# A change to a kernel

A Trainium2 kernel in raw Bass for eight cores. Each change is traced through the code before it is run; then its result is given, and at the end why.

## The inputs

From the reference program:

~~~python
D_MODEL = 2048
BATCH = 4
SEQ = 2048
DEPTH = 1
D_MIX = D_MODEL
D_RET = D_MIX // 2
D_S5 = D_MIX - D_RET
RET_HEADS = 4
RET_HEAD_DIM = D_RET // RET_HEADS
RET_CHUNK = 128
S5_GROUP = 16
S5_GROUPS = D_S5 // S5_GROUP
S5_STATE = 64
S5_DT_MIN = 0.001
S5_DT_MAX = 0.1
D_FF = -(-8 * D_MODEL // (3 * 256)) * 256
N_PROJ = 4 * D_RET + D_S5
ROPE_BASE = 10000.0
EPS = 1e-6
def setup_inputs(seed: int = 0) -> dict:
    key = jax.random.key(seed)
    ks = jax.random.split(key, 24)
    f32 = jnp.float32
    def nrm(k, shape, scale):
        return jax.random.normal(k, shape, f32) * scale
    n_idx = jnp.arange(S5_STATE, dtype=f32)
    x = nrm(ks[0], (BATCH, SEQ, D_MODEL), 1.0)
    c = nrm(ks[1], (BATCH, D_MODEL), 1.0)
    w_ada = nrm(ks[2], (DEPTH, D_MODEL, 6 * D_MODEL), D_MODEL ** -0.5)
    b_ada = nrm(ks[3], (DEPTH, 6 * D_MODEL), 0.01)
    norm1_w = 1.0 + nrm(ks[4], (DEPTH, D_MODEL), 0.02)
    w_in = nrm(ks[5], (DEPTH, D_MODEL, N_PROJ), D_MODEL ** -0.5)
    ret_norm_w = 1.0 + nrm(ks[6], (DEPTH, D_RET), 0.02)
    s5_a_re = -0.5 + nrm(ks[7], (DEPTH, S5_GROUPS, S5_STATE), 0.01)
    s5_a_im = math.pi * n_idx + nrm(ks[8], (DEPTH, S5_GROUPS, S5_STATE), 0.01)
    s5_log_step = jax.random.uniform(ks[9], (DEPTH, S5_GROUPS), f32,
                                     math.log(S5_DT_MIN), math.log(S5_DT_MAX))
    s5_b_re = nrm(ks[10], (DEPTH, S5_GROUPS, S5_STATE, S5_GROUP), (2 * S5_GROUP) ** -0.5)
    s5_b_im = nrm(ks[11], (DEPTH, S5_GROUPS, S5_STATE, S5_GROUP), (2 * S5_GROUP) ** -0.5)
    s5_c_re = nrm(ks[12], (DEPTH, S5_GROUPS, S5_GROUP, S5_STATE), 0.5)
    s5_c_im = nrm(ks[13], (DEPTH, S5_GROUPS, S5_GROUP, S5_STATE), 0.5)
    s5_d = nrm(ks[14], (DEPTH, S5_GROUPS, S5_GROUP), 1.0)
    w_glu = nrm(ks[15], (DEPTH, D_S5, D_S5), D_S5 ** -0.5)
    b_glu = nrm(ks[16], (DEPTH, D_S5), 0.01)
    w_out = nrm(ks[17], (DEPTH, D_MIX, D_MODEL), D_MIX ** -0.5)
    norm2_w = 1.0 + nrm(ks[18], (DEPTH, D_MODEL), 0.02)
    w_gate_up = nrm(ks[19], (DEPTH, D_MODEL, 2 * D_FF), D_MODEL ** -0.5)
    w_down = nrm(ks[20], (DEPTH, D_FF, D_MODEL), D_FF ** -0.5)
    final_norm_w = 1.0 + nrm(ks[21], (D_MODEL,), 0.02)
    return {'x': x, 'c': c, 'w_ada': w_ada, 'b_ada': b_ada, 'norm1_w': norm1_w,
            'w_in': w_in, 'ret_norm_w': ret_norm_w,
            's5_a_re': s5_a_re, 's5_a_im': s5_a_im, 's5_log_step': s5_log_step,
            's5_b_re': s5_b_re, 's5_b_im': s5_b_im, 's5_c_re': s5_c_re, 's5_c_im': s5_c_im,
            's5_d': s5_d, 'w_glu': w_glu, 'b_glu': b_glu, 'w_out': w_out,
            'norm2_w': norm2_w, 'w_gate_up': w_gate_up, 'w_down': w_down,
            'final_norm_w': final_norm_w}
~~~

## The kernel

This version passes the check below. Parts that the changes do not touch are left out, as marked.

~~~python
import collections
import numpy as np
import concourse.bass as bass
import concourse.mybir as mybir
from concourse.bass_utils import run_bass_kernel_spmd
F32 = mybir.dt.float32
BF16 = mybir.dt.bfloat16
AF = mybir.ActivationFunctionType
ALU = mybir.AluOpType
AX = mybir.AxisListType
D = 2048
NT = 1024
# ... lines 13 to 27 left out
def declare(nc):
    d = Names()
    def din(name, shape):
        return nc.dram_tensor(name, list(shape), F32, kind="ExternalInput").ap()
    d.xm = din("xm", [NT, D]); d.xp = din("xp", [NP, D])
    d.tab = din("tab", [128, 360])
    d.w_ada = din("w_ada", [24, 128, 8192]); d.b_ada = din("b_ada", [1, 6 * D]); d.fnw = din("fnw", [1, D])
    d.w_u = din("w_u", [2, 128, 8192]); d.w_kv = din("w_kv", [4, 128, 8192])
    d.w_qk = din("w_qk", [4, 128, 8192]); d.w_vg = din("w_vg", [4, 128, 8192])
    d.lam = din("lam", [128, 640]); d.bc = din("bc", [128, 2048])
# ... lines 38 to 40 left out
    d.ident = din("ident", [128, 128])
# ... lines 42 to 45 left out
    d.out = nc.dram_tensor("out", [NT, D], F32, kind="ExternalOutput").ap()
    d.w1s = nc.dram_tensor("w1s", [8, 128, 1024], BF16, kind="Internal").ap()
    d.cls = nc.dram_tensor("cls", [8, 128, 2, 4, 144], BF16, kind="Internal").ap()
    d.ks = nc.dram_tensor("ks", [8, 16, 8, 128], BF16, kind="Internal").ap()
    return d
class Map:
    def __init__(self, nc, base):
        self.nc, self.at = nc, base
    def __call__(self, name, shape, dt=F32):
        n = int(np.prod(shape[1:])) * (2 if dt == BF16 else 4)
        off = self.at
        self.at = off + -(-n // 32) * 32
        assert self.at <= 229344, (name, self.at)
        return self.nc.alloc_sbuf_tensor_at(name, list(shape), dt, offset=off)
def place(nc):
    t = Names()
    m = Map(nc, 16512)
    t.identb = m("identb", [128, 128], BF16)
# ... lines 64 to 66 left out
    fixb = m.at
    t.tab = m("tab_sb", [128, 360])
    t.tri = t.tab[:, 0:128]; t.pmask = t.tab[:, 128:136]
    t.n1w = t.tab[:, 136:152]; t.n2w = t.tab[:, 152:168]; t.badaT = t.tab[:, 168:264]; t.rnw = t.tab[:, 264:272]; t.bglu = t.tab[:, 272:280]
    t.kscale = t.tab[:, 280:312]; t.vdecay = t.tab[:, 312:344]; t.cT = t.tab[:, 344:360]
# ... lines 72 to 76 left out
    t.crep_at = m.at
    t.crep = m("crep", [128, 16, 128], BF16)
    zone = m.at
    t.hp = m("hp", [128, 16, NP], BF16); t.hm = m("hm", [128, 16, NT], BF16)
    ring = m.at
    t.ring = [m(f"ring{i}", [128, 8192], BF16) for i in range(3)]
    x = m.at
    t.utok = m("utok", [128, 2, 32, 128], BF16)
    t.w1 = [m(f"w1_{i}", [128, 4, 2, 128], BF16) for i in range(2)]
    t.cl = [m(f"cl_{i}", [128, 2, 4, 128], BF16) for i in range(2)]
    t.T = [m(f"T_{i}", [128, 8, 128], BF16) for i in range(2)]
    y = m.at
    m = Map(nc, x)
    t.xs = [m(f"xs{i}", [128, D]) for i in range(2)]; t.xn = [m(f"xn{i}", [128, D], BF16) for i in range(2)]
    t.junk = m("junk", [128, D], BF16)
    assert m.at <= y
    m = Map(nc, y)
    t.lam = m("s5_lam", [128, 640])
    t.Are, t.Aim, t.dtt = t.lam[:, 0:32], t.lam[:, 32:64], t.lam[:, 64:96]
    t.E = t.lam[:, 96:640].rearrange("p (a b) -> p a b", b=32)
    t.ar, t.ph, t.cre, t.cim, t.tA, t.tB, t.tC, t.tD = [m("s5_" + n, [128, 32]) for n in "ar ph cre cim tA tB tC tD".split()]
    vb = m.at
    t.eA, t.eF, t.mag, t.PWre, t.PWim = [m("s5_" + n, [128, 17, 32]) for n in "eA eF mag PWre PWim".split()]
    t.bc = m("s5_bc", [128, 2048])
# ... lines 101 to 116 stand in the diff
    t.vb = [m(f"vb{i}", [128, 4, 8, 16]) for i in range(2)]
    m = Map(nc, y)
    t.ustage = Map(nc, y + 8192)("ustage", [128, 32, 128], BF16)
    t.ssmg = m("ssmg", [128, 8, NT], BF16); t.stateb = m("stateb", [128, 4, 512], BF16)
    heads = m.at
    t.iota = m("iota_sb", [128, 256])
    t.cosp = m("cosp_sb", [128, 8, 128]); t.sinp = m("sinp_sb", [128, 8, 128])
    t.cosC = [m(f"cosC{i}", [128, 256]) for i in range(3)]; t.sinC = [m(f"sinC{i}", [128, 256]) for i in range(3)]
    t.frac = m("frac", [128, 256]); t.fabs = m("fabs", [128, 256]); t.prod = m("prod", [128, 256]); t.turn = m("turn", [128, 256])
    t.m1 = m("m1", [128, 2, 256]); t.m2 = m("m2", [128, 2, 256]); t.w = m("w_s5", [128, 2, 256]); t.r = m("r_s5", [128, 2, 256])
    t.m3 = m("m3", [128, 2, 128]); t.m4 = m("m4", [128, 2, 128])
    t.sp = [m(f"sprev{i}", [128, 2, 128], BF16) for i in range(2)]
    t.ub = [m(f"ub{i}", [128, 2, 256], BF16) for i in range(3)]
    t.ra = m("ra", [128, 2, 128]); t.rb = m("rb", [128, 2, 128])
    t.kp = [m(f"kp{i}", [128, 2, 128], BF16) for i in range(3)]; t.vp = [m(f"vp{i}", [128, 256], BF16) for i in range(3)]
    t.gy = m("gy", [128, 8, 8, 16], BF16)
    m = Map(nc, y)
    t.mixT = m("mixT", [128, 8, NT], BF16)
    m = Map(nc, heads)
    t.g1bc = m("g1bc", [128, D]); t.g2bc = m("g2bc", [128, D])
# ... lines 137 to 139 left out
    t.bst = m("bst", [128, 8, 6]); t.mv = m("mv", [128, 8, 2]); t.rsd = m("rsd", [128, 8])
    m = Map(nc, x)
# ... lines 142 to 144 left out
    assert m.at <= y
    m = Map(nc, zone)
# ... lines 147 to 150 left out
    assert m.at <= zone + 32768
    m = Map(nc, zone)
    t.xres = m("xres", [128, 8, D])
# ... lines 154 to 156 left out
def place_ffn(nc, t, fixb, ring, x, y, heads):
    wo = [ring + 16384 * (SLOT["WO", i] % 3) for i in range(3)]
    tail = Map(nc, heads + 16384)
    t.h2T = [tail(f"h2T{i}", [128, NT], BF16) for i in range(12)]
    crep = Map(nc, t.crep_at)
    t.h2T += [crep(f"h2T{i}", [128, NT], BF16) for i in range(12, 14)]
    m = Map(nc, wo[1])
# ... lines 164 to 166 left out
    m = Map(nc, wo[0])
    t.wgu += [m(f"wgu{i}", [128, 2, 16, 128], BF16) for i in range(1, 3)]
    m = Map(nc, wo[2])
    t.act = [m(f"act{i}", [128, NT], BF16) for i in range(8)]
    m = Map(nc, heads)
    t.act += [m(f"act{i}", [128, NT], BF16) for i in range(8, 12)]
    m = Map(nc, x + 16384)
    t.dw = [m(f"dw{i}", [128, 512]) for i in range(2)]
    t.xn2 = [m(f"xn2_{i}", [128, D], BF16) for i in range(2)]
    assert m.at <= y
    m = Map(nc, x + 18432)
    t.sgb = [m(f"sgb{i}", [128, 512], BF16) for i in range(2)]
    t.act += [m(f"act{i}", [128, NT], BF16) for i in range(12, 16)]
    m = Map(nc, y + 18432)
    t.act.append(m("act16", [128, NT], BF16))
    assert m.at <= heads
    m = Map(nc, fixb)
    t.act.append(m("act17", [128, NT], BF16))
    assert m.at <= t.crep_at
    wd = [Map(nc, x), Map(nc, y)]
    t.wd = [m(f"wd{i}", [128, 18, 512], BF16) for i, m in enumerate(wd)]
    wl = [Map(nc, x), Map(nc, y)]
    t.wl = [wl[i % 2](f"wl{i}", [128, 8, 512], BF16) for i in range(4)]
    m = Map(nc, heads + 16384)
    t.fnw = m("fnw_sb", [128, D]); t.ob = [m(f"ob{i}", [128, D]) for i in range(2)]
    m = Map(nc, y + 16384)
    t.junk2 = m("junk2", [128, D], BF16)
# ... lines 194 to 200 stand in the diff
    "pe_kv krot kp vp vdec pe_st st "
    "pe_qk rot rot_out pe_vg vg pe_sc scv sca pe_out gst gmv gsr grs yn rtok pe_rt mix "
    "pe_glu sgl ms "
    "pe_wo wm xo n2_sq n2_sr n2_rs n2_xn n2_tr n2_h n2_hv mod2 "
    "pe_gu sl act dmul pe_dn xd fsq fsr frs fob"
).split()
class Sems(collections.namedtuple("Sems", SEM_NAMES)):
    pass
def semaphores(nc):
# ... lines 210 to 216 stand in the diff
class Chain:
    def __init__(self, eng, sem):
        self.eng, self.sem, self.n = eng, sem, 0
    def __call__(self, ins):
        self.n += 1
        ins.then_inc(self.sem, 1)
    def sync(self):
        if self.n:
            self.eng.wait_ge(self.sem, self.n)
def consumed(s, q):
    kind, i = RING[q]
    if kind == "A":
        return s.pe_ada, i + 1
    if kind == "U":
        return s.pe_u, 16 * (i + 1)
    if kind == "KV":
        return s.pe_kv, 8 * (i + 1)
    if kind == "QK":
# ... lines 235 to 240 left out
def landed(e, s, kind, i):
    q = SLOT[kind, i]
    e.wait_ge(s.d_ring[q % 3], 16 * (q // 3 + 1))
# ... lines 244 to 256 left out
def proj_free(e, s, r):
    if r < 3:
        return
    kind, i = PROJ[r - 3]
    if kind == "U":
        e.wait_ge(s.u, i + 1)
    elif kind == "KV":
        e.wait_ge(s.vp, i + 1)
        e.wait_ge(s.krot, 2 * i + 2)
    elif kind == "QK":
        e.wait_ge(s.rot, 2 * i + 2)
    elif kind == "VG":
        e.wait_ge(s.vg, 2 * i + 2)
    elif kind == "GLU":
        e.wait_ge(s.sgl, i + 1)
    elif kind == "A":
        e.wait_ge(s.ada, i + 1)
    else:
        e.wait_ge(s.wm, i + 1)
def bank_bf(t, i):
    return t.b[i][:].bitcast(BF16)
# ... lines 278 to 291 stand in the diff
    elif j % 2:
        e.wait_ge(s.n1_hv, (j - 16) // 2 + 1)
    else:
        e.wait_ge(s.n1_h, 16 + (j - 16) // 2 + 1)
def kv(*tiles):
    return [("KV", i) for i in tiles]
STEPS = (run("A", 8, 1) + kv(0, 1, 3, 4, 6, 7, 9, 10) + run("U", 16, 14),
         run("U", 31, 1) + kv(12, 13, 14, 16, 17, 18, 20, 21, 22, 24, 25, 26, 28, 29, 30, 31) + run("A", 12, 1) + run("QK", 0, 5))
STEP = {PLACE[tile]: (half, n - 1) for half, tiles in enumerate(STEPS) for n, tile in enumerate(tiles)}
def s5_slot(r):
    return STEP.get(r, (None, None))
LOADS = {("U", 15): (11, 12), ("KV", 7): (13, 14), ("U", 31): (16,), ("KV", 15): (15, 17), ("KV", 23): (19, 18), ("KV", 31): (20, 21)}
PIECES = [(b, 128 * b, min(512, 1024 - 128 * b)) for b in range(8)] + [(b, 128 * b + 512, 512 - 128 * b) for b in range(4)]
POFF = [sum(1024 - 128 * x for x in range(b)) for b in range(8)]
def ffn_tile(i):
    part = 0
    while i >= 4 * PARTS[part] + 32:
        i -= 4 * PARTS[part] + 32
        part += 1
    return part, i
def ffn_index(part, j):
    return sum(4 * n + 32 for n in PARTS[:part]) + j
def down_tile(part, q):
    return (q // 4, q % 4) if part == 2 else (q % 8, q // 8)
def strided(x):
# ... lines 317 to 328 stand in the diff
    for cc in range(8):
        store(cc)
    stored(e, s)
    def mats(cc):
        i = cc % 2
        if cc >= 2:
            e.wait_ge(s.pe_S, 4 * (cc - 1))
        else:
            e.wait_ge(s.tz, 2)
        e.dma_start(out=t.w1[i][:], in_=d.w1s[cc].rearrange("p (a r n) -> p a r n", a=4, r=2)).then_inc(s.d_w1[i], 16)
        if cc >= 2:
            e.wait_ge(s.pe_y, 4 * (cc - 1))
        e.dma_start(out=t.cl[i][:], in_=d.cls[cc, :, :, :, 0:128]).then_inc(s.d_ct[i], 16)
        for k in range(8):
            e.dma_start(out=t.T[i][16 * k:16 * k + 16, :, 0:(k + 1) * 16], in_=d.ks[cc, :, :, (7 - k) * 16:128]).then_inc(s.d_ct[i], 16)
    mats(0); mats(1)
    e.dma_start(out=t.iota[:], in_=d.iota[:]).then_inc(s.d_iota, 16)
    for x, y in ((t.cosp, d.cosp), (t.sinp, d.sinp)):
        e.dma_start(out=x[:].rearrange("p a b -> p (a b)"), in_=y[:]).then_inc(s.d_rp, 16)
    for cc in range(2, 8):
        if cc == 5:
            e.wait_ge(s.pe_trp, 16)
            e.wait_ge(s.u, 24)
            e.dma_start(out=t.utok[:, 0], in_=t.ustage[:]).then_inc(s.d_us, 16)
# ... lines 353 to 360 left out
    for x, y in ((t.cosk, d.cosk), (t.sink, d.sink)):
        e.dma_start(out=x[:], in_=y[:]).then_inc(s.d_kq, 16)
    e.wait_ge(s.ft, 16)
    for x, seg, sem in ((t.g1bc, 2, s.d_g1), (t.g2bc, 5, s.d_g2)):
        e.dma_start(out=x[:], in_=d.b_ada[0:1, seg * D:(seg + 1) * D].partition_broadcast(128)).then_inc(sem, 16)
# ... lines 366 to 368 left out
    for tt in (0, 1, 2, 4, 5, 6, 7, 3):
# ... lines 370 to 375 left out
        e.dma_start(out=t.xres[:, tt, :], in_=strided(d.xm)[tt]).then_inc(s.d_xres[tt], 16)
    e.wait_ge(s.pe_gu, 176)
    e.dma_start(out=t.fnw[:], in_=d.fnw[0:1, :].partition_broadcast(128)).then_inc(s.d_fnw, 16)
    for tt in range(8):
        e.wait_ge(s.fob, tt + 1)
        e.dma_start(out=strided(d.out)[tt], in_=t.ob[tt % 2][:]).then_inc(s.d_out[tt % 2], 16)
    for i in range(2):
        e.wait_ge(s.d_out[i], 64)
def pool_program(nc, d, t, s):
    e = nc.gpsimd
    src = {"A": d.w_ada, "U": d.w_u, "KV": d.w_kv, "QK": d.w_qk, "VG": d.w_vg, "WO": d.w_out}
    def load(q):
        if q >= 3:
            sem, n = consumed(s, q - 3)
            e.wait_ge(sem, n)
        kind, i = RING[q]
        if kind == "A":
            seg, cg = ADA[i]
            w = d.w_ada[seg * 4 + cg]
        else:
# ... lines 396 to 417 stand in the diff
    e.wait_ge(s.p_dve, P_PW)
    pb = Chain(e, s.pbk)
    def c_powers(cc):
        k = slice(4 * cc, 4 * cc + 4)
        def C(x):
            return x[:, k, :].unsqueeze(2).to_broadcast([128, 4, 9, 16])
# ... lines 424 to 454 stand in the diff
        tokens(i)
    load(9); load(10)
    e.wait_ge(s.n1_sq, 16)
    e.wait_ge(s.n1_tr, 32)
    for i in range(2):
        e.memset(t.T[i][:], 0.0).then_inc(s.tz, 1)
    def prefix_key(n):
        e.wait_ge(s.krot, 2 * n + 2)
        if n >= 3:
            e.wait_ge(s.pe_st, n - 2)
        e.tensor_tensor(t.kp[n % 3][:, 0, :], t.ra[:, 0, :], t.rb[:, 1, :], op=ALU.subtract).then_inc(s.kp, 1)
        e.tensor_tensor(t.kp[n % 3][:, 1, :], t.ra[:, 1, :], t.rb[:, 0, :], op=ALU.add).then_inc(s.kp, 1)
    def previous_states(k):
        e.wait_ge(s.m34, 2 * k + 2)
        if k >= 2:
            e.wait_ge(s.pe_y, k - 1)
        e.tensor_tensor(t.sp[k % 2][:, 0, :], t.m3[:, 0, :], t.m4[:, 1, :], op=ALU.subtract).then_inc(s.sprev, 1)
        e.tensor_tensor(t.sp[k % 2][:, 1, :], t.m3[:, 1, :], t.m4[:, 0, :], op=ALU.add).then_inc(s.sprev, 1)
    def whole_turns(k):
        if k == 0:
            e.wait_ge(s.d_iota, 16)
# ... lines 476 to 478 left out
    def rotated(k):
# ... lines 480 to 483 left out
        e.tensor_tensor(t.w[:, 1, :], t.m1[:, 1, :], t.m2[:, 0, :], op=ALU.subtract).then_inc(s.w, 1)
# ... lines 485 to 502 left out
    for r in range(MAIN):
# ... lines 504 to 508 left out
        for q in LOADS.get((kind, i), ()):
            load(q)
    def rotary(j):
# ... lines 512 to 519 left out
        e.tensor_tensor(dst[:, 0, c], t.rt[0][:], t.rt[2][:], op=ALU.subtract).then_inc(s.rot_out, 1)
# ... lines 521 to 537 left out
    while q <= SLOT["VG", 1]:
        load(q)
        q += 1
    for h in range(1, 4):
# ... lines 542 to 546 left out
        while q <= (None, SLOT["VG", 2], SLOT["VG", 3], SLOT["WO", 2])[h]:
            load(q)
            q += 1
    gate(3, 0); gate(3, 1)
    load(q)
# ... lines 552 to 580 left out
def pe_program(nc, d, t, s):
# ... lines 582 to 584 left out
    def ada(r, a):
        bank = r % 3 if a >= 8 else a % 2
        if a >= 8:
            proj_free(e, s, r)
        elif a >= 2:
            e.wait_ge(s.ada, a - 1)
        w = t.ring[landed(e, s, "A", a)]
        for kc in range(16):
            ins = e.matmul(t.b[bank][:], t.crep[:, kc, :], w[:, kc * 512:(kc + 1) * 512], start=(kc == 0), stop=(kc == 15))
        ins.then_inc(s.pe_ada, 1)
    def normed(i):
        e.wait_ge(s.n1_xn, i + 1)
        for half in range(2):
            j = 2 * i + half
            if j >= 3:
                normed_out(e, s, j - 3)
            for f in range(8):
                ins = e.transpose(bank_bf(t, XB[j % 3])[:, f * 128:(f + 1) * 128], t.xn[i % 2][:, (half * 8 + f) * 128:(half * 8 + f + 1) * 128], t.identb[:])
            ins.then_inc(s.n1_tr, 1)
    def s5_matrices(cc):
        def free(q):
            if q >= 2:
                e.wait_ge(s.prep, q - 1)
        e.wait_ge(s.bst, 2 * cc + 2)
        q = 3 * cc
        free(q)
# ... lines 611 to 617 stand in the diff
        for half in range(2):
            q = 3 * cc + 1 + half
            free(q)
            rows = slice(64 * half, 64 * half + 64)
# ... lines 622 to 650 stand in the diff
        cg, j = divmod(i, 16)
        blk, j = divmod(j, 8)
        w = t.ring[landed(e, s, "U", cg)] if j == 0 and blk == 0 else t.ring[SLOT["U", cg] % 3]
        x = t.hm if blk else t.hp
        proj_free(e, s, r)
        if r < 2:
            e.wait_ge(s.ada, 7 + r)
        for kc in range(16):
            if r == 0:
                e.wait_ge(s.modp, kc + 1)
            elif r == 8:
                if kc in MOD_ACT:
                    e.wait_ge(s.moda, MOD_ACT.index(kc) + 1)
                else:
                    e.wait_ge(s.modm, 17 + kc - len([f for f in MOD_ACT if f < kc]))
            ins = e.matmul(t.b[r % 3][:], x[:, kc, j::8] if blk else x[:, kc, j * 128:(j + 1) * 128], w[:, kc * 512:(kc + 1) * 512], start=(kc == 0), stop=(kc == 15))
        ins.then_inc(s.pe_u, 1)
    def kv_tile(r, n):
# ... lines 669 to 684 left out
    def u_blocks(k):
        if k % 16 == 0:
            e.wait_ge(s.u, 16 * (k // 16 + 1))
            if k:
                e.wait_ge(s.d_us, 16)
# ... lines 690 to 694 left out
        for g in range(2):
            for blk in range(2):
                ins = e.transpose(bank_bf(t, 4)[:, (2 * g + blk) * 128:(2 * g + blk + 1) * 128], t.utok[:, blk, l + g, :], t.identb[:])
        ins.then_inc(s.pe_trp, 1)
    def s_block(k):
        cc = k // 4
        if k % 4 == 0:
            e.wait_ge(s.d_w1[cc % 2], 16 * (cc // 2 + 1))
# ... lines 703 to 709 left out
    def outputs(k):
        cc = k // 4
        e.wait_ge(s.sprev, 2 * k + 2)
        if k % 4 == 0:
            e.wait_ge(s.d_ct[cc % 2], 144 * (cc // 2 + 1))
# ... lines 715 to 718 left out
        for g in range(2):
            rows = slice(64 * g, 64 * g + 64)
            o = t.b[(6, 3)[g]][:, (k % 4) * 128:(k % 4 + 1) * 128]
            e.matmul(o, t.ub[k % 3][:, g, 128:256], t.T[cc % 2][:, 2 * (k % 4) + g, :], start=True, stop=False)
            for r in range(2):
                ins = e.matmul(o, t.sp[k % 2][rows, r, :], t.cl[cc % 2][rows, r, k % 4, :], start=False, stop=(r == 1))
        ins.then_inc(s.pe_y, 1)
    def to_features(cc, half):
# ... lines 727 to 730 left out
        for i in range(4 * half, 4 * half + 4):
            ins = e.transpose(bank_bf(t, 4)[:, (4 + i % 4) * 128:(5 + i % 4) * 128], t.gy[:, 7 - i, :, :].rearrange("p g c -> p (g c)"), t.identb[:])
# ... lines 733 to 755 left out
    for r in range(MAIN):
# ... lines 757 to 764 left out
        else:
            ada(r, i)
        s5_after(r)
        if r < 8:
            normed(8 + r)
# ... lines 770 to 825 left out
    def ret_transpose(h, half):
# ... lines 827 to 829 left out
        for dc in range(2):
            for i in range(4):
                ins = e.transpose(bank_bf(t, 3)[:, (dc * 4 + i) * 128:(dc * 4 + i + 1) * 128], t.rtok[4 * half + i][:, dc * 128:(dc + 1) * 128], t.identb[:])
# ... lines 833 to 844 left out
    for h in range(4):
# ... lines 846 to 854 left out
        for a in ADA_QK[h]:
            ada(r, a)
# ... lines 857 to 866 left out
        for a in ADA_VG[h]:
            ada(r, a)
            r += 1
        if h == 0:
            glu(r)
            r += 16
            ada(r, 16)
# ... lines 874 to 881 left out
    def norm2_transpose(tt):
        e.wait_ge(s.n2_xn, tt + 1)
        for half in range(2):
# ... lines 885 to 887 left out
            for f in range(8):
                ins = e.transpose(bank_bf(t, 4 + j % 4)[:, f * 128:(f + 1) * 128], t.xn2[tt % 2][:, (half * 8 + f) * 128:(half * 8 + f + 1) * 128], t.identb[:])
# ... lines 890 to 949 left out
def act_program(nc, d, t, s):
    e = nc.scalar
    e.wait_ge(s.d_tab, 16)
    e.activation(t.condb[:], t.cT[:], AF.Silu).then_inc(s.condb, 1)
    def square(i):
        tokens_landed(e, s, i)
        if i:
            e.wait_ge(s.n1_sq, i)
        e.activation(t.junk[:], token_tile(t, i)[:], AF.Square, accum_out=t.ssq[:, i:i + 1]).then_inc(s.n1_sq, 1)
        e.wait_ge(s.n1_sq, i + 1)
        if i == 0:
            e.wait_ge(s.p_dve, 2)
        e.activation(t.rstd[:, i:i + 1], t.ssq[:, i:i + 1], AF.Sqrt, scale=1.0 / D, bias=t.eps[:, 0:1]).then_inc(s.n1_sr, 1)
    def normed(i):
        for half in range(2 if i < 8 else 1):
            j = 2 * i + half
            h, c = (t.hp, i * 128) if i < 8 else (t.hm, (i - 8) * 128)
            e.wait_ge(s.n1_tr, j + 1)
            if i == 8:
                stored(e, s)
            e.copy(h[:, half * 8:half * 8 + 8, c:c + 128], bank_bf(t, XB[j % 3]).rearrange("p (a b) -> p a b", a=8)).then_inc(s.n1_h, 1)
# ... lines 971 to 977 stand in the diff
            if k == 0:
                e.copy(t.w1o[i][:], bank_bf(t, 6 + q % 2)).then_inc(s.prep, 1)
            else:
                e.copy(t.ko[i][:, k - 1::2, :], t.b[6 + q % 2][0:16, :].rearrange("p (a b) -> p a b", a=4)).then_inc(s.prep, 1)
    e.wait_ge(s.d_lam, 16)
    e.activation(t.dtt[:], t.dtt[:], AF.Exp).then_inc(s.p_act, 1)
    e.wait_ge(s.p_dve, P_EA)
    e.activation(t.mag[:], t.eA[:], AF.Exp).then_inc(s.p_act, 1)
    e.wait_ge(s.p_dve, P_F)
    e.activation(t.PWim[:], t.eF[:], AF.Sin, scale=TWO_PI).then_inc(s.p_act, 1)
    e.activation(t.eA[:], t.eF[:], AF.Abs).then_inc(s.p_act, 1)
    e.wait_ge(s.p_act, 4)
# ... lines 990 to 1004 stand in the diff
    s5_matrices(7)
    square(8)
    def tables(k):
        i = k % 3
        if k >= 3:
            e.wait_ge(s.m34, 2 * k - 4)
        e.wait_ge(s.fr2, k + 1)
        e.activation(t.sinC[i][:], t.frac[:], AF.Sin, scale=-TWO_PI).then_inc(s.tab, 1)
        e.activation(t.fabs[:], t.frac[:], AF.Abs).then_inc(s.tab1, 1)
        e.wait_ge(s.tab1, k + 1)
        e.activation(t.cosC[i][:], t.fabs[:], AF.Sin, scale=-TWO_PI, bias=t.halfpi[:, 0:1]).then_inc(s.tab, 1)
    def turns(k):
        if k == 0:
            e.wait_ge(s.d_iota, 16)
        else:
            e.wait_ge(s.fr2, k)
        e.activation(t.prod[:], t.iota[:], AF.Copy, scale=t.ph8[:, k:k + 1]).then_inc(s.prod, 1)
    def u_tile(r, i):
# ... lines 1023 to 1044 left out
    def u_blocks(k):
# ... lines 1046 to 1048 left out
        e.copy(t.ub[k % 3][:], bank_bf(t, 4)[:, 0:512].rearrange("p (a b) -> p a b", a=2)).then_inc(s.ub, 1)
# ... lines 1050 to 1055 left out
    def to_features(cc, half):
        e.wait_ge(s.pe_ft, 2 * cc + half + 1)
        e.copy(t.ssmg[:, cc, half * 512:half * 512 + 512], bank_bf(t, 4)[:, 512:1024]).then_inc(s.ft, 1)
# ... lines 1059 to 1079 left out
    for r in range(MAIN):
# ... lines 1081 to 1084 left out
        if kind == "U":
            u_tile(r, i)
            if r < 8:
                if r < 7:
                    square(9 + r)
                normed(8 + r)
# ... lines 1091 to 1117 left out
    def mixed(h, half):
# ... lines 1119 to 1122 left out
        for dc in range(2):
            e.activation(t.mixT[:, 2 * h + dc, half * 512:half * 512 + 512], bank_bf(t, 3)[:, dc * 512:dc * 512 + 512], AF.Copy, scale=t.rnw[:, 2 * h + dc:2 * h + dc + 1]).then_inc(s.mix, 1)
# ... lines 1125 to 1155 left out
    def square2(tt):
# ... lines 1157 to 1161 left out
        e.activation(t.rstd2[:, tt:tt + 1], t.ssq2[:, tt:tt + 1], AF.Sqrt, scale=1.0 / D, bias=t.eps[:, 0:1]).then_inc(s.n2_sr, 1)
    def normed2(tt):
# ... lines 1164 to 1166 left out
        for f in range(8):
            e.activation(t.h2T[f][:, tt * 128:(tt + 1) * 128], bank_bf(t, 4 + 2 * tt % 4)[:, f * 128:(f + 1) * 128], AF.Identity,
# ... lines 1169 to 1181 left out
    for tt in range(8):
# ... lines 1183 to 1188 left out
        e.activation(t.rstdf[:, tt:tt + 1], q, AF.Sqrt, scale=1.0 / D, bias=t.eps[:, 0:1]).then_inc(s.fsr, 1)
P_EA, P_F, P_PW = 6, 12, 14
def dve_program(nc, d, t, s):
# ... lines 1192 to 1202 left out
    def magnitudes():
        e.wait_ge(s.d_lam, 16)
# ... lines 1205 to 1209 left out
        assert p.n == P_EA
    def turns():
        v(e.tensor_scalar(t.tB[:], t.ph[:], 8.0, None, op0=ALU.mult))
        v(e.tensor_scalar(t.tC[:], t.tB[:], ROUND, -ROUND, op0=ALU.add, op1=ALU.add))
        v(e.tensor_tensor(t.ph8[:], t.tB[:], t.tC[:], op=ALU.subtract))
# ... lines 1215 to 1217 left out
        v(e.tensor_tensor(t.eF[:], t.eF[:], t.eA[:], op=ALU.subtract))
        assert p.n == P_F
    def input_matrices():
# ... lines 1221 to 1223 left out
        assert p.n == P_PW
# ... lines 1225 to 1236 left out
        v(e.tensor_tensor(t.tC[:], t.tA[:], t.Aim[:], op=ALU.mult))
        v(e.tensor_tensor(t.cim[:], t.cim[:], t.tC[:], op=ALU.subtract))
        v(e.tensor_tensor(t.cim[:], t.cim[:], t.tD[:], op=ALU.mult))
        def bc(x):
            return x[:].unsqueeze(2).to_broadcast([128, 32, 16])
        e.wait_ge(s.d_bc, 16)
        v(e.tensor_tensor(t.bbre[:], t.Bre[:], bc(t.cre), op=ALU.mult))
        v(e.tensor_tensor(t.tE[:], t.Bim[:], bc(t.cim), op=ALU.mult))
        v(e.tensor_tensor(t.bbre[:], t.bbre[:], t.tE[:], op=ALU.subtract))
        v(e.tensor_tensor(t.bbim[:], t.Bim[:], bc(t.cre), op=ALU.mult))
        v(e.tensor_tensor(t.tE[:], t.Bre[:], bc(t.cim), op=ALU.mult))
        v(e.tensor_tensor(t.bbim[:], t.bbim[:], t.tE[:], op=ALU.add))
        e.wait_ge(s.d_tab, 16)
        e.tensor_scalar(t.vdecm[:], t.vdecay[:], t.pmask[:, 0:1], None, op0=ALU.mult).then_inc(s.vdec, 1)
    def b_powers(cc):
        k = slice(4 * cc, 4 * cc + 4)
        def B(x):
            return x[:, k, :].unsqueeze(2).to_broadcast([128, 4, 8, 16])
# ... lines 1255 to 1267 stand in the diff
        seg, cg = ADA[a]
        bank = t.b[PLACE["A", a] % 3 if a >= 8 else a % 2]
        c = slice(cg * 512, (cg + 1) * 512)
        f = slice(4 * cg, 4 * cg + 4)
        e.wait_ge(s.pe_ada, a + 1)
        if seg in (2, 5):
            g = t.g1bc if seg == 2 else t.g2bc
            e.wait_ge(s.d_g1 if seg == 2 else s.d_g2, 16)
            e.tensor_tensor(g[:, c], bank[:], g[:, c], op=ALU.add).then_inc(s.ada, 1)
            return
        vc.sync()
        if a > 8:
            e.wait_ge(s.mod2, a - 8)
        for i in range(4):
            ins = e.scalar_tensor_tensor(t.diag[:, i, :], bank[:, i * 128:(i + 1) * 128], 1.0, t.identb[:], op0=ALU.mult, op1=ALU.mult, accum_out=t.ared[:, i:i + 1])
        ins.then_inc(s.ada, 1)
        e.wait_ge(s.ada, a + 1)
        b = t.badaT[:, seg * 16 + 4 * cg:seg * 16 + 4 * cg + 4]
        if seg in (0, 3):
            out = t.sh1 if seg == 0 else t.sh2
            ins = e.tensor_tensor(out[:, f], t.ared[:], b, op=ALU.add)
        else:
            out, w = (t.a1, t.n1w) if seg == 1 else (t.a2, t.n2w)
            vc(e.scalar_tensor_tensor(t.ared2[:], t.ared[:], 1.0, b, op0=ALU.add, op1=ALU.add)); vc.sync()
            ins = e.tensor_tensor(out[:, f], t.ared2[:], w[:, f], op=ALU.mult)
        if seg in (0, 1):
            vc(ins); vc.sync()
        else:
            ins.then_inc(s.mod2, 1)
    def normed(i):
        q = t.rstd[:, i:i + 1]
        e.wait_ge(s.n1_sr, i + 1)
        e.reciprocal(q, q).then_inc(s.n1_rs, 1)
        e.wait_ge(s.n1_rs, i + 1)
        if i >= 2:
            e.wait_ge(s.n1_tr, 2 * i - 2)
        e.tensor_scalar(t.xn[i % 2][:], token_tile(t, i)[:], q, None, op0=ALU.mult).then_inc(s.n1_xn, 1)
    def modulate(h, fc, sem):
        e.tensor_scalar(h, h, t.a1[:, fc:fc + 1], t.sh1[:, fc:fc + 1], op0=ALU.mult, op1=ALU.add).then_inc(sem, 1)
    e.wait_ge(s.d_identb, 16)
    def second_half(i):
        c = (i - 8) * 128
        e.wait_ge(s.n1_tr, 2 * i + 2)
        if i == 8:
            stored(e, s)
        e.tensor_copy(t.hm[:, 8:16, c:c + 128], bank_bf(t, XB[(2 * i + 1) % 3]).rearrange("p (a b) -> p a b", a=8)).then_inc(s.n1_hv, 1)
    magnitudes()
# ... lines 1315 to 1336 stand in the diff
        normed(i)
        if i > 8:
            second_half(i - 1)
        if i == 12:
            normed_out(e, s, 22); normed_out(e, s, 23)
        if i >= 12:
            for fc in range(4 * i - 48, 4 * i - 44):
                modulate(t.hm[:, fc, 0:512], fc, s.modm)
    second_half(15)
    normed_out(e, s, 30); normed_out(e, s, 31)
    for fc in range(16):
        if fc not in MOD_ACT:
            modulate(t.hm[:, fc, 512:1024], fc, s.modm)
    def phases(k):
        if k:
            e.wait_ge(s.tab, 2 * k)
        e.wait_ge(s.turn, k + 1)
        e.wait_ge(s.prod, k + 1)
        e.scalar_tensor_tensor(t.frac[:], t.turn[:], ROUND, t.prod[:], op0=ALU.subtract, op1=ALU.subtract).then_inc(s.fr2, 1)
    def two(x, c=slice(0, 256)):
        return x[:, c].unsqueeze(1).to_broadcast([128, 2, c.stop - c.start])
    def rotate(k):
        S = t.b[5][:].rearrange("p (a b) -> p a b", a=2)
        e.wait_ge(s.pe_S, k + 1)
        e.wait_ge(s.tab, 2 * k + 2)
# ... lines 1362 to 1379 left out
    def prefix_key(r, n):
        k = t.b[r % 3][:, 0:256].rearrange("p (a b) -> p a b", a=2)
        e.wait_ge(s.pe_kv, n + 1)
        e.wait_ge(s.d_rp, 32)
# ... lines 1384 to 1404 left out
    for r in range(MAIN):
# ... lines 1406 to 1409 left out
        elif kind == "A":
            ada(i)
        s5_last(r)
    def qk_tile(r, j):
# ... lines 1414 to 1420 left out
        elif q == 4 and h == 0:
            e.wait_ge(s.d_kq, 32)
# ... lines 1423 to 1438 left out
    def group_norm(h, half):
        for g in (2 * half, 2 * half + 1):
# ... lines 1441 to 1444 left out
            for k in range(2):
                y = t.b[6 + (i // 2) % 2][:, k * 256:(k + 1) * 256]
                e.bn_stats(t.bst[:, 2 * g + k, :], y).then_inc(s.gst, 1)
            for k in range(2):
                e.wait_ge(s.gst, i + k + 1)
                e.bn_aggr(t.mv[:, 2 * g + k, :], t.bst[:, 2 * g + k, :]).then_inc(s.gmv, 1)
# ... lines 1451 to 1453 left out
            for k in range(2):
# ... lines 1455 to 1457 left out
                e.tensor_scalar(t.yn[k][:], y, t.mv[:, 2 * g + k, 0:1], t.rsd[:, 2 * g + k:2 * g + k + 1], op0=ALU.subtract, op1=ALU.mult).then_inc(s.yn, 1)
    for h in range(4):
# ... lines 1460 to 1466 left out
        for a in ADA_QK[h]:
            ada(a)
        scores(h)
        for a in ADA_VG[h]:
            ada(a)
        if h == 0:
# ... lines 1473 to 1476 left out
            ada(16)
# ... lines 1478 to 1492 left out
    def normed2(tt):
        e.wait_ge(s.n2_tr, 2 * tt + 2)
        for f in range(8, 16):
            e.tensor_scalar(t.h2T[f][:, tt * 128:(tt + 1) * 128], bank_bf(t, 5 + 2 * tt % 4)[:, (f - 8) * 128:(f - 7) * 128],
# ... lines 1497 to 1516 left out
    def last_norm(tt):
# ... lines 1518 to 1521 left out
        if tt == 0:
            e.wait_ge(s.d_fnw, 16)
# ... lines 1524 to 1563 left out
def make_in_maps(inp):
# ... lines 1565 to 1594 left out
    def beside(a, b):
        return weights(np.concatenate([a.reshape(D, 4, 1, 256), b.reshape(D, 4, 1, 256)], axis=2).reshape(D, 2048), 512)
    def rows(a):
# ... lines 1598 to 1602 left out
    lam = np.concatenate([pair2(g("s5_a_re")[0]), pair2(g("s5_a_im")[0]), pair2(np.repeat(g("s5_log_step")[0][:, None], 64, axis=1)),
# ... lines 1604 to 1608 left out
    common = dict(
        w_ada=weights(g("w_ada")[0], 512), b_ada=g("b_ada")[0][None, :], fnw=g("final_norm_w")[None, :],
        w_u=weights(u, 512), w_kv=beside(k, v), w_qk=beside(q, k), w_vg=beside(v, gg),
        lam=np.ascontiguousarray(lam), bc=np.ascontiguousarray(bc),
# ... lines 1613 to 1616 left out
        ident=np.eye(128, dtype=f32),
        iota=np.tile(np.arange(1, 257, dtype=f32)[None, :], (128, 1)),
        cosp=rows(cos_all), sinp=rows(sin_all),
    )
    maps = []
    for r in range(8):
# ... lines 1623 to 1625 left out
        m["xm"] = np.ascontiguousarray(x[b, here])
        m["xp"] = np.ascontiguousarray(x[b, order])
        m["tab"] = np.ascontiguousarray(np.concatenate([tri, np.full((128, 8), float(half), f32)] + table + [pl(c[b], 16)], axis=1))
# ... lines 1629 to 1632 left out
        maps.append(m)
# ... lines 1634 to 1643 left out
~~~

## The check

Each version is built for the chip and then run in the instruction-level simulator with its race detector on. The run must end, and the outputs must be finite and agree with the reference within bounds. A version can fail by a data race, a semaphore race, a deadlock, NaN or inf, wrong values, a read of memory that it has not written, or a refusal by the build. The simulator fills memory that was never written with NaN and refuses most reads of bytes that still belong to an earlier tile.

## Change 1, to the kernel above

~~~diff
--- before.py
+++ after.py
@@ -101,16 +101,17 @@
     t.Bre, t.Bim, t.Cre, t.Cim = [t.bc[:, i * 512:(i + 1) * 512].rearrange("p (a b) -> p a b", b=16) for i in range(4)]
     t.Crn, t.bbre, t.bbim, t.tE = [m("s5_" + n, [128, 32, 16]) for n in "Crn bbre bbim tE".split()]
     t.pb = [m(f"pb{i}", [128, 4, 9, 16]) for i in range(2)]
-    t.Bst = [m(f"Bst{r}", [128, 4, 8, 16], BF16) for r in range(2)]
+    t.Bst = [[m(f"Bst{r}{i}", [128, 4, 8, 16], BF16) for r in range(2)] for i in range(1)]
     t.CLb = [m(f"CLb{i}", [128, 2, 4, 9, 16], BF16) for i in range(2)]
     t.w1o = [m(f"w1o{i}", [128, 1024], BF16) for i in range(2)]; t.ko = [m(f"ko{i}", [16, 8, 128], BF16) for i in range(2)]
     t.Dd = m("Dd", [16, 1024], BF16)
     t.xs.append(m("xs2", [128, D]))
     m = Map(nc, zone + 32768)
-    t.CLb += [m(f"CLb{i}", [128, 2, 4, 9, 16], BF16) for i in range(2, 4)]
+    t.CLb += [m(f"CLb{i}", [128, 2, 4, 9, 16], BF16) for i in range(2, 8)]
+    t.Bst.append([m(f"Bst{r}1", [128, 4, 8, 16], BF16) for r in range(2)])
     t.w1o += [m(f"w1o{i}", [128, 1024], BF16) for i in range(2, 4)]; t.ko += [m(f"ko{i}", [16, 8, 128], BF16) for i in range(2, 4)]
-    m = Map(nc, zone + 49152)
-    t.xs += [m(f"xs{i}", [128, D]) for i in range(3, 5)]
+    assert m.at <= zone + 57344
+    t.xs.append(Map(nc, zone + 57344)("xs3", [128, D]))
     m = Map(nc, y)
     t.xm = [m(f"xm{i}", [128, D]) for i in range(3)] + t.xs[2:3]
     m = Map(nc, vb)
@@ -194,7 +195,7 @@
     m = Map(nc, t.crep_at)
     t.junkf = m("junkf", [128, D], BF16)
 SEM_NAMES = (
-    "d_tab d_identb d_lam d_bc d_Dd d_iota d_us d_rp d_fnw d_kq d_g1 d_g2 "
+    "d_tab d_identb d_lam d_bc d_cls d_Dd d_iota d_us d_rp d_fnw d_kq d_g1 d_g2 "
     "condb crep pe_ada ada vchain p_dve p_act n1_sq n1_sr n1_rs n1_xn n1_tr n1_h n1_hv modp modm moda "
     "cneg vbk bst pbk clb pe_prep prep tz "
     "pe_u u prod turn fr2 tab1 tab ub pe_trp pe_S m12 w scan m34 sprev gelu pe_y pe_ft ft "
@@ -210,7 +211,7 @@
     s = Sems(*[nc.alloc_semaphore(n) for n in SEM_NAMES])
     def slots(name, k):
         return [nc.alloc_semaphore(f"{name}{i}") for i in range(k)]
-    s.d_ring = slots("d_ring", 3); s.d_xs = slots("d_xs", 5); s.d_xm = slots("d_xm", 4); s.d_st = slots("d_st", 4); s.d_w1 = slots("d_w1", 2); s.d_ct = slots("d_ct", 2)
+    s.d_ring = slots("d_ring", 3); s.d_xs = slots("d_xs", 4); s.d_xm = slots("d_xm", 4); s.d_st = slots("d_st", 4); s.d_w1 = slots("d_w1", 2); s.d_ct = slots("d_ct", 2)
     s.d_xres = slots("d_xres", 8); s.d_q = slots("d_q", 1)
     s.d_wgu = slots("d_wgu", 3); s.d_wd = slots("d_wd", 2); s.d_wl = slots("d_wl", 4); s.d_out = slots("d_out", 2)
     return s
@@ -278,14 +279,15 @@
 XB = (3, 4, 5)
 MOD_ACT = (2, 5, 7, 10, 13, 15)
 def token_tile(t, i):
-    return t.xs[i % 5] if i < 8 else t.xm[i % 4]
+    return t.xs[i % 4] if i < 8 else t.xm[i % 4]
 def token_sem(s, i):
-    return s.d_xs[i % 5] if i < 8 else s.d_xm[i % 4]
+    return s.d_xs[i % 4] if i < 8 else s.d_xm[i % 4]
 def tokens_landed(e, s, i):
-    e.wait_ge(token_sem(s, i), 16 * (i // 5 + 1 if i < 8 else (i - 8) // 4 + 1))
+    e.wait_ge(token_sem(s, i), 16 * (i // 4 + 1 if i < 8 else (i - 8) // 4 + 1))
 def stored(e, s):
     for i in range(4):
-        e.wait_ge(s.d_st[i], 96)
+        e.wait_ge(s.d_st[i], 64)
+    e.wait_ge(s.d_cls, 128)
 def normed_out(e, s, j):
     if j < 16:
         e.wait_ge(s.n1_h, j + 1)
@@ -317,12 +319,10 @@
     return x.rearrange("(c i) f -> i c f", i=8)
 def sp_program(nc, d, t, s):
     e = nc.sync
-    e.dma_start(out=t.tab[:], in_=d.tab[:]).then_inc(s.d_tab, 16)
-    e.dma_start(out=t.lam[:], in_=d.lam[:]).then_inc(s.d_lam, 16)
     def store(cc):
         i = cc % 4
         e.wait_ge(s.clb, 2 * cc + 2)
-        e.dma_start(out=d.cls[cc].rearrange("p r a b -> p (r a b)"), in_=t.CLb[i][:].rearrange("p r a e c -> p (r a e c)")).then_inc(s.d_st[i], 16)
+        e.dma_start(out=d.cls[cc].rearrange("p r a b -> p (r a b)"), in_=t.CLb[cc][:].rearrange("p r a e c -> p (r a e c)")).then_inc(s.d_cls, 16)
         e.wait_ge(s.prep, 3 * cc + 3)
         e.dma_start(out=d.w1s[cc], in_=t.w1o[i][:]).then_inc(s.d_st[i], 16)
         e.dma_start(out=d.ks[cc], in_=t.ko[i][:]).then_inc(s.d_st[i], 16)
@@ -396,22 +396,23 @@
             w = d.w_glu if kind == "GLU" else src[kind][i]
         e.dma_start(out=t.ring[q % 3][:], in_=w).then_inc(s.d_ring[q % 3], 16)
     def tokens(i):
-        if 5 <= i < 8:
-            e.wait_ge(s.n1_xn, i - 4)
+        if 4 <= i < 8:
+            e.wait_ge(s.n1_xn, i - 3)
         elif i == 11:
             e.wait_ge(s.n1_xn, 8)
         elif i >= 12:
             e.wait_ge(s.n1_xn, i - 3)
         x = d.xp[i * 128:(i + 1) * 128, :] if i < 8 else d.xm[(i - 8) * 128:(i - 7) * 128, :]
         e.dma_start(out=token_tile(t, i)[:], in_=x).then_inc(token_sem(s, i), 16)
+    e.dma_start(out=t.lam[:], in_=d.lam[:]).then_inc(s.d_lam, 16)
+    e.dma_start(out=t.tab[:], in_=d.tab[:]).then_inc(s.d_tab, 16)
+    e.dma_start(out=t.identb[:], in_=d.ident[:]).then_inc(s.d_identb, 16)
     e.dma_start(out=t.bc[:], in_=d.bc[:]).then_inc(s.d_bc, 16)
-    tokens(0)
-    load(0)
-    e.dma_start(out=t.identb[:], in_=d.ident[:]).then_inc(s.d_identb, 16)
+    tokens(0); load(0)
     tokens(1); load(1)
     e.dma_start(out=t.Dd[:], in_=d.Ddiag[:]).then_inc(s.d_Dd, 16)
     tokens(2); load(2)
-    tokens(3); tokens(4)
+    tokens(3)
     e.wait_ge(s.d_bc, 16)
     e.tensor_scalar(t.Crn[:], t.Cre[:], -1.0, None, op0=ALU.mult).then_inc(s.cneg, 1)
     e.wait_ge(s.cneg, 1)
@@ -424,31 +425,27 @@
         def W(x):
             return x[:, 8:17, k].rearrange("p e k -> p k e").unsqueeze(3).to_broadcast([128, 4, 9, 16])
         x, y = t.pb
-        if cc >= 4:
-            e.wait_ge(s.pe_prep, 3 * (cc - 4) + 3)
-            e.wait_ge(s.d_st[cc % 4], 48)
         if cc:
             e.wait_ge(s.clb, 2 * cc)
         pb(e.tensor_tensor(x[:], C(t.Cre), W(t.PWre), op=ALU.mult))
         pb(e.tensor_tensor(y[:], C(t.Cim), W(t.PWim), op=ALU.mult)); pb.sync()
-        e.tensor_tensor(t.CLb[cc % 4][:, 0], x[:], y[:], op=ALU.subtract).then_inc(s.clb, 1)
+        e.tensor_tensor(t.CLb[cc][:, 0], x[:], y[:], op=ALU.subtract).then_inc(s.clb, 1)
         e.wait_ge(s.clb, 2 * cc + 1)
         pb(e.tensor_tensor(x[:], C(t.Crn), W(t.PWim), op=ALU.mult))
         pb(e.tensor_tensor(y[:], C(t.Cim), W(t.PWre), op=ALU.mult)); pb.sync()
-        e.tensor_tensor(t.CLb[cc % 4][:, 1], x[:], y[:], op=ALU.subtract).then_inc(s.clb, 1)
+        e.tensor_tensor(t.CLb[cc][:, 1], x[:], y[:], op=ALU.subtract).then_inc(s.clb, 1)
     c_powers(0)
-    load(3); tokens(5)
-    c_powers(1)
-    load(4); tokens(6)
-    c_powers(2)
-    load(5); tokens(7)
+    load(3); tokens(4)
+    c_powers(1); c_powers(2)
+    load(4); tokens(5)
     c_powers(3); c_powers(4)
-    load(6)
+    load(5); tokens(6)
     c_powers(5)
+    load(6); tokens(7)
+    c_powers(6)
     load(7)
-    c_powers(6)
+    c_powers(7)
     load(8)
-    c_powers(7)
     e.wait_ge(s.bst, 16)
     e.wait_ge(s.clb, 16)
     for i in range(8, 16):
@@ -611,7 +608,7 @@
         for pair in range(4):
             for r in range(2):
                 k = pair * 2 + r
-                ins = e.transpose(bank_bf(t, 6 + q % 2)[:, k * 128:(k + 1) * 128], t.Bst[r][:, pair].rearrange("p a b -> p (a b)"), t.identb[:])
+                ins = e.transpose(bank_bf(t, 6 + q % 2)[:, k * 128:(k + 1) * 128], t.Bst[cc % 2][r][:, pair].rearrange("p a b -> p (a b)"), t.identb[:])
         ins.then_inc(s.pe_prep, 1)
         e.wait_ge(s.clb, 2 * cc + 2)
         e.wait_ge(s.d_Dd, 16)
@@ -622,29 +619,27 @@
             for pair in range(4):
                 g = 8 * cc + 2 * pair + half
                 for r in range(2):
-                    ins = e.matmul(t.b[6 + q % 2][0:16, pair * 128:(pair + 1) * 128], t.Bst[r][rows, pair, 0, :],
-                                   t.CLb[cc % 4][rows, r, pair, 1:9, :].rearrange("p a b -> p (a b)"), start=(r == 0), stop=(r == 1))
+                    ins = e.matmul(t.b[6 + q % 2][0:16, pair * 128:(pair + 1) * 128], t.Bst[cc % 2][r][rows, pair, 0, :],
+                                   t.CLb[cc][rows, r, pair, 1:9, :].rearrange("p a b -> p (a b)"), start=(r == 0), stop=(r == 1))
                     if r == 0:
                         e.matmul(t.b[6 + q % 2][0:16, pair * 128 + 112:(pair + 1) * 128], t.identb[0:16, 0:16], t.Dd[:, g * 16:(g + 1) * 16], start=False, stop=False)
             ins.then_inc(s.pe_prep, 1)
     e.wait_ge(s.crep, 1)
     e.wait_ge(s.d_identb, 16)
-    normed(0); ada(None, 0)
-    normed(1); ada(None, 1)
+    ada(None, 0); normed(0)
+    ada(None, 1); normed(1)
     s5_matrices(0)
-    normed(2); ada(None, 2)
+    normed(2)
     s5_matrices(1)
-    normed(3); normed(4)
+    ada(None, 2); normed(3)
     s5_matrices(2)
-    ada(None, 3)
-    s5_matrices(3)
-    normed(5)
-    s5_matrices(4)
-    ada(None, 4)
+    ada(None, 3); normed(4)
+    s5_matrices(3); s5_matrices(4)
+    ada(None, 4); normed(5)
     s5_matrices(5)
-    normed(6); ada(None, 5)
+    ada(None, 5); normed(6)
     s5_matrices(6)
-    normed(7); ada(None, 6)
+    ada(None, 6); normed(7)
     s5_matrices(7)
     ada(None, 7)
     def u_tile(r, i):
@@ -971,7 +966,7 @@
     def s5_matrices(cc):
         i = cc % 4
         if cc >= 4:
-            e.wait_ge(s.d_st[i], 48)
+            e.wait_ge(s.d_st[i], 32)
         for k in range(3):
             q = 3 * cc + k
             e.wait_ge(s.pe_prep, q + 1)
@@ -990,15 +985,15 @@
     e.activation(t.PWre[:], t.eA[:], AF.Sin, scale=-TWO_PI, bias=t.halfpi[:, 0:1]).then_inc(s.p_act, 1)
     square(0); normed(0)
     square(1); normed(1)
-    square(2)
     s5_matrices(0)
-    normed(2)
+    square(2); normed(2)
     s5_matrices(1)
     square(3); normed(3)
+    s5_matrices(2)
     square(4); normed(4)
-    s5_matrices(2); s5_matrices(3)
+    s5_matrices(3); s5_matrices(4)
     square(5); normed(5)
-    s5_matrices(4); s5_matrices(5)
+    s5_matrices(5)
     square(6); normed(6)
     s5_matrices(6)
     square(7); normed(7)
@@ -1255,13 +1250,14 @@
         def W(x):
             return x[:, 0:8, k].rearrange("p e k -> p k e").unsqueeze(3).to_broadcast([128, 4, 8, 16])
         x, y = t.vb
+        if cc >= 2:
+            e.wait_ge(s.pe_prep, 3 * cc - 3)
         if cc:
-            e.wait_ge(s.pe_prep, 3 * cc)
             e.wait_ge(s.bst, 2 * cc)
         for r, (pa, pb, op) in enumerate(((t.PWre, t.PWim, ALU.subtract), (t.PWim, t.PWre, ALU.add))):
             vb(e.tensor_tensor(x[:], B(t.bbre), W(pa), op=ALU.mult))
             vb(e.tensor_tensor(y[:], B(t.bbim), W(pb), op=ALU.mult)); vb.sync()
-            e.tensor_tensor(t.Bst[r][:], x[:], y[:], op=op).then_inc(s.bst, 1)
+            e.tensor_tensor(t.Bst[cc % 2][r][:], x[:], y[:], op=op).then_inc(s.bst, 1)
             e.wait_ge(s.bst, 2 * cc + r + 1)
     vb = Chain(e, s.vbk)
     def ada(a):
@@ -1315,22 +1311,25 @@
     turns()
     normed(0)
     input_matrices()
-    normed(1); ada(0)
+    ada(0); normed(1)
     b_powers(0)
-    ada(1); normed(2)
+    ada(1)
     b_powers(1)
-    ada(2); normed(3); normed(4)
-    b_powers(2); b_powers(3)
-    ada(3); normed(5)
+    normed(2)
+    b_powers(2)
+    ada(2); normed(3)
+    b_powers(3)
+    ada(3); normed(4)
     b_powers(4); b_powers(5)
-    ada(4); normed(6)
+    ada(4); normed(5)
     b_powers(6)
-    ada(5); normed(7)
+    ada(5); normed(6)
     b_powers(7)
+    ada(6); normed(7)
     e.wait_ge(s.n1_h, 16)
     for fc in range(12):
         modulate(t.hp[:, fc, :], fc, s.modp)
-    ada(6); ada(7)
+    ada(7)
     for fc in range(12, 16):
         modulate(t.hp[:, fc, :], fc, s.modp)
     for i in range(8, 16):
~~~

### Trace

1. Hunks in order.
   - place: `t.Bst` becomes two pairs (pair 1 in hm's zone). `CLb` goes from 4 tiles to 8. `xs` goes from 5 to 4, with xs3 at zone+57344.
   - SEM_NAMES gains `d_cls`; `d_xs` loses one slot.
   - token_tile, token_sem and tokens_landed use modulo 4. `stored` waits d_st 64 plus d_cls 128.
   - SP: the tab and lam loads leave; the cls store increments d_cls and reads `CLb[cc]`.
   - Pool: lam, tab and identb are loaded first; tokens wait from i=4; c_powers drops its waits; loads are reordered.
   - PE: `Bst[cc % 2]`, `CLb[cc]`, new call order.
   - ACT: d_st 32, new order.
   - DVE: b_powers waits `3 * cc - 3` from cc=2, new order.

2. Space in hm's zone. hm starts at zone+32768, since hp takes 16·1024·2 bytes. A CLb tile is 2·4·9·16·2 = 2304 bytes, and six make 13824. Two Bst tiles of 1024 make 2048. Two w1o make 4096 and two ko make 4096. The sum is 24064, and the room up to zone+57344 is 24576, so `assert m.at <= zone + 57344` holds by 512 bytes. xs3 takes 8192 and ends at zone+65536, exactly where ring begins. The y map is unchanged in size: the outer Bst list has `range(1)` with two 1024-byte tiles. Names Bst00, Bst10, Bst01, Bst11 are distinct. `t.xs[2:3]` is still xs2.

3. Token slots. xs0 holds 0,4; xs1 holds 1,5; xs2 holds 2,6; xs3 holds 3,7. tokens(4) waits n1_xn 1 and tokens(7) waits n1_xn 4, so normed(i-4) has read the slot. square(i-4) preceded it through n1_sr and n1_rs. The landed counts are 16 for i<4 and 32 for 4 to 7, one increment per use, each second one issued after the first wait was met. xm3 is xs2: tokens(11) waits n1_xn 8, past its last user, token 6.

4. Store counts. Slot i of d_st now gets w1s and ks for cc=i and cc=i+4: 32 after the first, 64 after both. ACT at cc=4..7 waits 32. The increments for cc+4 come only after prep 3(cc+4)+3, which ACT produces after that wait, so 32 cannot be met by them. The Trainium skill's DMA page warns that an intermediate value does not tell which bytes landed; 32 is the sum of all DMAs issued on that semaphore by then. d_cls gets 8·16 = 128 and is only waited on at its total.

5. Can c_powers overwrite a live CLb without its old waits? Each cc owns its tile, so nothing is reused. The scratch pb is still held by `e.wait_ge(s.clb, 2 * cc)` and by clb 2cc+1 between the halves.

6. Bst reuse. b_powers(2) waits pe_prep 3: all three groups of s5_matrices(0), transposes and matmuls. b_powers(7) waits 18, which covers cc=5, the same parity. vb scratch is held by bst 2cc. For cc=1, pair 1 is fresh and needs no PE wait.

7. hm is written over Bst1, CLb2 to 7, w1o, ko and xs3. ACT normed(8) and DVE second_half(8) both call `stored` first. d_st 64 follows prep, hence pe_prep, hence every PE read of Bst and CLb; d_cls 128 covers the cls reads. xs3's last readers are square(7) and normed(7). Both precede n1_xn 9, which PE normed(8) needs before the n1_tr those writers wait for. SP's reads of d.cls in `mats` also follow `stored`. CLb0 and 1 lie from y+37504, clear of xm0 to 2, which end at y+24576.

8. Startup loads. lam, tab and identb are issued by Pool with no wait before them; consumers wait d_lam, d_tab and d_identb as before. identb casts fp32 to bf16, which the skill's DMA page permits only from GpSimd, where it already was. SP now starts with clb 2, which needs nothing from SP.

9. Deadlock, first trips.
   - DVE normed(0) needs ACT square(0), and input_matrices brings p_dve to 14, releasing Pool's c_powers(0).
   - PE runs ada 0 (load0) and normed(0) with xn 1; ACT normed(0) then square(1) gives normed(1).
   - DVE ada(0) needs pe_ada 1: met.
   - PE ada 1, normed(1), then s5_matrices(0) with bst 2 and clb 2. Its q=2 waits prep 1, which ACT gives after normed(1).
   - DVE ada(1), b_powers(1), then normed(2) needs ACT square(2), which follows s5_matrices(0): met.
   - PE normed(2), then s5_matrices(1) needs bst 4, reached before normed(2), and clb 4, after load3 (pe_ada 1) and tokens(4) (xn 1).

10. Middle trips.
    - DVE b_powers(2) needs pe_prep 3, then ada(2) needs pe_ada 3. PE reaches ada 2 after matrices 1, with load2 and s.ada 1.
    - normed(3): ACT square(3) after matrices 1. PE matrices 2 needs bst 6 and clb 6.
    - b_powers(3) needs pe_prep 6; ada(3) uses load3; normed(4) follows ACT square(4), after ACT matrices 2.
    - PE matrices 3 needs bst 8 and clb 8, after load4 (pe_ada 2) and tokens(5) (xn 2).
    - b_powers(4) needs pe_prep 9 and b_powers(5) needs 12, that is matrices 3. These need only bst 8, normed(4) and ACT, none of which waits for b_powers(5).
    - Matrices 4 needs bst 10, clb 10 and ACT's d_st[0] 32 from store(0).

11. Last trips.
    - ada 4 uses load4, then normed(5) follows ACT matrices 4.
    - Matrices 5 needs bst 12, already reached, and clb 12 after load5 (pe_ada 3) and tokens(6) (xn 3).
    - b_powers(6) needs pe_prep 15.
    - ada 5, normed(6), then matrices 6 with bst 14 and clb 14 after load6 (pe_ada 4) and tokens(7) (xn 4).
    - b_powers(7) needs 18. ada 6 uses load6; normed(7) follows square(7).
    - Matrices 7 needs bst 16 and clb 16, after load7 (pe_ada 5).
    - ada 7, and load8 on pe_ada 6. No cycle is met. RING's first entries are not printed; the A order is implied by the calls, and the load order is still ascending.

12. Is the modulate split still right? Before, fc 0 to 11 followed ada(0..5); now they follow ada(0..6), and fc 12 to 15 still follow ada(7). ada writes end in `vc(ins); vc.sync()`. PE's first U tile waits ada 7 and then 8, unchanged in meaning.

13. PSUM. ada uses banks 0 and 1, normed 3 to 5, prep 6 and 7. ada a waits s.ada a-1, normed waits the third earlier evacuation, prep waits q-1. The order change moves none of these. utok over xs0 and xs1 is written only after U tiles, which wait modp and thus n1_h 16.

14. Nothing open remains in the printed lines. The riskiest new access is hm being written over the added CLb, Bst and xs3, closed by `e.wait_ge(s.d_cls, 128)`, d_st 64 and the n1_xn chain. The forecast is a pass, with the residual risk in unprinted lines.

Verdict before the run: it passes the check (chance of passing: 90 in 100).

### Result

The version passed the check. It also gave the right result on a Trainium2 chip.

## Why change 1 passed

A near version failed with a semaphore race:

~~~text
SemaphoreRace: SP (I-278) increments semaphore 215:d_st0 from 48 to 64 and is not ordered after Activation (I-11545)'s wait for it >= 48, which can be met by SP (I-258) (incremented it to 16), SP (I-260) (incremented it to 32), SP (I-261) (incremented it to 48) and also by SP (I-260) (incremented it to 32), SP (I-261) (incremented it to 48) and this update: on hardware the wait may pass after either.
~~~

From that version to this one:

~~~diff
--- before.py
+++ after.py
@@ -196,5 +196,5 @@
     t.junkf = m("junkf", [128, D], BF16)
 SEM_NAMES = (
-    "d_tab d_identb d_lam d_bc d_Dd d_iota d_us d_rp d_fnw d_kq d_g1 d_g2 "
+    "d_tab d_identb d_lam d_bc d_cls d_Dd d_iota d_us d_rp d_fnw d_kq d_g1 d_g2 "
     "condb crep pe_ada ada vchain p_dve p_act n1_sq n1_sr n1_rs n1_xn n1_tr n1_h n1_hv modp modm moda "
     "cneg vbk bst pbk clb pe_prep prep tz "
@@ -287,5 +287,6 @@
 def stored(e, s):
     for i in range(4):
-        e.wait_ge(s.d_st[i], 96)
+        e.wait_ge(s.d_st[i], 64)
+    e.wait_ge(s.d_cls, 128)
 def normed_out(e, s, j):
     if j < 16:
@@ -322,5 +323,5 @@
         i = cc % 4
         e.wait_ge(s.clb, 2 * cc + 2)
-        e.dma_start(out=d.cls[cc].rearrange("p r a b -> p (r a b)"), in_=t.CLb[cc][:].rearrange("p r a e c -> p (r a e c)")).then_inc(s.d_st[i], 16)
+        e.dma_start(out=d.cls[cc].rearrange("p r a b -> p (r a b)"), in_=t.CLb[cc][:].rearrange("p r a e c -> p (r a e c)")).then_inc(s.d_cls, 16)
         e.wait_ge(s.prep, 3 * cc + 3)
         e.dma_start(out=d.w1s[cc], in_=t.w1o[i][:]).then_inc(s.d_st[i], 16)
@@ -406,7 +407,7 @@
     e.dma_start(out=t.lam[:], in_=d.lam[:]).then_inc(s.d_lam, 16)
     e.dma_start(out=t.tab[:], in_=d.tab[:]).then_inc(s.d_tab, 16)
+    e.dma_start(out=t.identb[:], in_=d.ident[:]).then_inc(s.d_identb, 16)
     e.dma_start(out=t.bc[:], in_=d.bc[:]).then_inc(s.d_bc, 16)
     tokens(0); load(0)
-    e.dma_start(out=t.identb[:], in_=d.ident[:]).then_inc(s.d_identb, 16)
     tokens(1); load(1)
     e.dma_start(out=t.Dd[:], in_=d.Ddiag[:]).then_inc(s.d_Dd, 16)
@@ -966,5 +967,5 @@
         i = cc % 4
         if cc >= 4:
-            e.wait_ge(s.d_st[i], 48)
+            e.wait_ge(s.d_st[i], 32)
         for k in range(3):
             q = 3 * cc + k
~~~

The riskiest place is ACT's reuse of `w1o[i]` and `ko[i]` at cc 4 to 7, guarded by a count on `s.d_st[i]`. That count proves completion only if no later DMA can add to it before the DMAs it counts have landed.

Before the change, `c_powers(4)` waited `e.wait_ge(s.d_st[cc % 4], 48)`. Store 4's cls DMA needs clb 10, so it was issued only after all three DMAs of store 0 had landed.

The change gives every cc its own CLb tile and removes that wait. In the near version the cls store still incremented `d_st[i]` while needing only clb, so Pool running ahead could release it before ACT's wait. The message shows this: I-278 raises d_st0 from 48 to 64, and 48 can also be reached by I-260, I-261 and I-278, without I-258. I-278 is cls store 4: `d_st0` serves cc 0 and 4, SP issues the stores in order, and this is the first increment after store 0's three. The `identb` load that the repair also moves touches no `d_st` count.

Here cls uses `d_cls`, waited for only at 128, the total of eight stores. `d_st[i]` keeps w1s and ks: 32, then 64. The second pair follows `e.wait_ge(s.prep, 3 * cc + 3)`, and ACT increments that prep only after its wait for 32.

The rule comes from the message and from the Trainium skill's DMA page: DMAs in flight on one semaphore can fill each other's counts.

The trace in hindsight. The forecast was right. Step 4 decided it: the increments for cc+4 follow a prep that ACT produces after its wait, and `d_cls` is waited for only at its total.

A false step: step 10 says of matrices 3 "These need only bst 8, normed(4) and ACT". They also need clb 8, as that step lists earlier, and `d_Dd`. Neither depends on `b_powers(5)`, so the conclusion stands. Step 12 is loose: by `e.wait_ge(s.ada, 7 + r)` the first U tile waits for 7 and the second for 8. Step 14 put the main risk at `hm`; the near version failed at the partial count of step 4.

The sums recount: 24064 of 24576 bytes, and CLb from y+37504.

Steps 9 to 11 rested on RING's unprinted order, and step 13 on the unprinted utok writes. The simulator pass settles deadlock and races for this build; the chip run settles the result there.

To carry over. When extra buffers let a wait on a shared DMA semaphore be removed, check that every later increment of it still comes after the DMAs that each remaining partial count stands for have landed; otherwise give the freed DMA its own semaphore.
